# A change to a kernel

A Trainium2 kernel in Tile. Each change is traced through the code before it is run; then its result is given, and at the end why.

## The inputs

From the reference program:

~~~python
D_MODEL = 1024
BATCH = 1
SEQ = 512
DEPTH = 1
CTX_LEN = 256
GRID_W = 64
EPS = 1e-6
MIX_WIDTH = D_MODEL
GLA_WIDTH = MIX_WIDTH // 2
DIFF_WIDTH = MIX_WIDTH - GLA_WIDTH
GLA_HEADS = 4
GLA_DV = GLA_WIDTH // GLA_HEADS
GLA_DK = GLA_DV // 2
GLA_QK = GLA_HEADS * GLA_DK
GLA_GATE_RANK = 16
GLA_GATE_NORM = 16.0
GLA_CHUNK = 64
DIFF_HEADS = 4
DIFF_DV = DIFF_WIDTH // DIFF_HEADS
DIFF_DH = DIFF_DV // 2
ROPE_BASE = 10000.0
ROPE_AXIS_DIM = DIFF_DH // 2
Q_BLOCK = 128
FFN_HIDDEN = ((8 * D_MODEL // 3 + 255) // 256) * 256
IN_SIZES = (GLA_QK, GLA_QK, GLA_WIDTH, GLA_WIDTH, 2 * GLA_GATE_RANK, DIFF_WIDTH, DIFF_WIDTH, DIFF_WIDTH)
W_IN_COLS = sum(IN_SIZES)
CHUNK = 64
D_FF = 2816
A_HEADS = 8
A_HEAD_DIM = 64
A_Q_W = A_HEADS * A_HEAD_DIM
IDX_HEADS = 8
IDX_DIM = 64
TOPK_MAX = 256
B_HEADS = 8
QK_NOPE = 64
QK_ROPE = 32
V_DIM = 64
Q_LORA = 384
KV_LORA = 256
B_V_W = B_HEADS * V_DIM
ROPE_THETA = 10000.0
NUM_BUCKETS = 32
MAX_DISTANCE = 128
IN_COLS = sum(IN_SIZES_2)
def setup_inputs(seed=0):
    out = dict(first_inputs(seed))
    for name, value in second_inputs(seed + 1).items():
        if name != "x":
            out[name + "_2"] = value
    return out
def setup_inputs(seed=0):
    import zlib
    import numpy as np
    out = dict(_drawn_inputs(seed))
    spreads = {}
    factors = {'b_mod': 3.929,
     'norm1_g': 8.0,
     'gla_gate_bias': 8.0,
     'gla_norm_g': 8.0,
     'diff_q_norm_g': 8.0,
     'diff_k_norm_g': 8.0,
     'diff_lambda_q': 8.0,
     'diff_lambda_k': 8.0,
     'diff_norm_g': 36.022,
     'norm2_g': 8.0,
     'b_ada_2': 4.072,
     'g_ffn1_2': 8.0,
     'g_mix_2': 7.828,
     'g_cq_2': 8.0,
     'w_uq_2': 3.414,
     'g_ckv_2': 8.0,
     'w_uk_2': 3.861,
     'rel_bias_2': 20.722,
     'g_ffn2_2': 7.447}
    for name, (base, spread) in spreads.items():
        noise = np.random.default_rng([zlib.crc32(name.encode()), seed]).standard_normal(out[name].shape)
        drawn = base * np.exp(spread * noise) if base else spread * noise
        out[name] = __import__('jax').numpy.asarray(drawn.astype(out[name].dtype))
    for name, factor in factors.items():
        out[name] = (out[name] * factor).astype(out[name].dtype)
    return out
~~~

## The kernel

This version passes the check below. Parts that the changes do not touch are left out, as marked.

~~~python
from contextlib import ExitStack
from itertools import islice
import numpy as np
import concourse.bass as bass
import concourse.tile as tile
from concourse import mybir
from concourse._compat import with_exitstack
F32 = mybir.dt.float32
F32R = mybir.dt.float32r
BF16 = mybir.dt.bfloat16
I32 = mybir.dt.int32
U8 = mybir.dt.uint8
AF = mybir.ActivationFunctionType
ALU = mybir.AluOpType
AX = mybir.AxisListType
NT = 512
NCX = 256
KD = 8
EPS = 1e-6
BIG = 1.0e30
TAKEN = -3.0e38
LEVELS = (64, 32, 16, 8, 4, 2, 1)
GROUPS = ((0, 5), (5, 5), (10, 5), (15, 7))
NHID = 22
NA, NE, ND = 14, 4, 20
PG, PB, PC = 2, 4, 2
def _bucket_steps():
    n_at = list(range(0, 8)) + [8, 12, 16, 23, 32, 46, 64, 91]
    order, steps = [15], [-float(1 << 30)]
    for b in range(14, -1, -1):
        order.append(b)
        steps.append(-(n_at[b + 1] - 1.0))
    for b in range(1, 16):
        order.append(16 + b)
        steps.append(float(n_at[b]))
    return order, steps
# ... lines 37 to 45 left out
    row, col = (t // 64).astype(np.float32), (t % 64).astype(np.float32)
# ... lines 47 to 74 left out
_CONST_A = ("ident", "perm", "dmask", "freq", "steps", "q4mask")
def _feat(v):
    v = np.asarray(v)
    v = v.reshape(v.shape[:-1] + (v.shape[-1] // 128, 128))
    return np.moveaxis(v, -1, 0)
def _rows(w, kt):
    w = np.asarray(w)
    m = w.shape[1] // 128
    return np.ascontiguousarray(w.reshape(kt, 128, m, 128).transpose(2, 1, 0, 3)).reshape(m, 128, kt * 128)
def _modw(w):
    w = np.asarray(w)
    n = w.shape[1] // 1024
    return np.ascontiguousarray(w.reshape(8, 128, n, 8, 4, 32).transpose(2, 0, 1, 4, 3, 5)).reshape(n, 8, 128, 1024)
_SMALLS = (
# ... lines 89 to 92 left out
def pack(inp):
# ... lines 94 to 97 left out
    sm = {}
# ... lines 99 to 101 left out
        sm[a] = _feat(g[b][0])
# ... lines 103 to 111 left out
    order, _ = _bucket_steps()
# ... lines 113 to 118 left out
    sm["rb"] = np.tile(rb, (4, 1))
    sm["rb_prev"] = np.tile(rp, (4, 1))
# ... lines 121 to 135 left out
    out["w_gd"] = np.ascontiguousarray(np.tile(gd.reshape(8, 128, 32).transpose(1, 0, 2), (1, 1, 4))).reshape(128, 1024)
    def tokw(v, per):
        kt, n = v.shape[0] // 128, v.shape[1]
        return np.ascontiguousarray(v.reshape(kt // per, per, 128, n).transpose(0, 2, 1, 3)).reshape(kt // per, 128, per * n)
# ... lines 140 to 147 left out
    def ffn(a, b, name):
        t = _rows(a, 8)
        out[name + "_in"] = np.ascontiguousarray(t.reshape(2, NHID, 128, 1024).transpose(1, 2, 0, 3)).reshape(NHID, 128, 2048)
        for i, (k0, n) in enumerate(GROUPS):
            out[f"{name}_out{i}"] = _rows(b[k0 * 128:(k0 + n) * 128], n)
# ... lines 153 to 170 left out
def kernel_body(ctx: ExitStack, tc: tile.TileContext, A: dict, out: bass.AP, dbg=None):
    nc = tc.nc
    V, SC, PE, GP = nc.vector, nc.scalar, nc.tensor, nc.gpsimd
    const = ctx.enter_context(tc.tile_pool(name="const", bufs=1))
    sp = ctx.enter_context(tc.tile_pool(name="s", bufs=1))
    sq_p = ctx.enter_context(tc.tile_pool(name="sq", bufs=5))
    wr = ctx.enter_context(tc.tile_pool(name="wr", bufs=3))
    wh = ctx.enter_context(tc.tile_pool(name="wh", bufs=8))
    wl = ctx.enter_context(tc.tile_pool(name="wl", bufs=8))
    dram = ctx.enter_context(tc.tile_pool(name="dram", bufs=1, space=bass.MemoryType.DRAM))
    tiny = ctx.enter_context(tc.tile_pool(name="tiny", bufs=10))
    ps_p = ctx.enter_context(tc.tile_pool(name="ps", bufs=1, space=bass.MemoryType.PSUM))
    def S(name, dt=F32):
        return sp.tile([128, 1024], dt, tag="a", name=name, bufs=NA)
    def E(name, dt=F32):
        return sp.tile([128, 1024], dt, tag="e", name=name, bufs=NE)
    def D(name, dt=F32):
        return sp.tile([128, 1024], dt, tag="d", name=name, bufs=ND)
    def SQ(name):
        return sq_p.tile([128, 256], F32, tag="sq", name=name)
    def T(name, n=4, dt=F32):
        t = tiny.tile([128, 16], dt, tag="t", name=name)
        return t[:, :n]
    def M(name, n=8):
        t = tiny.tile([128, 16], F32, tag="m", name=name, bufs=8)
        return t[:, :n]
    def G(name="g"):
        return ps_p.tile([128, 512], F32, tag="g", name=name, bufs=PG)
    def B(name="a"):
        return ps_p.tile([128, 512], F32, tag="b", name=name, bufs=PB)
    def C(name="c"):
        return ps_p.tile([128, 512], F32, tag="c", name=name, bufs=PC)
    def see(name, ap):
        if dbg is not None and name in dbg:
            nc.sync.dma_start(out=dbg[name], in_=ap)
    c3 = const.tile([128, 24], F32, name="c3")
    nc.sync.dma_start(out=c3, in_=A["c3"])
    widths = {"ident": 128, "perm": 128, "dmask": 32, "freq": 16, "steps": 1, "q4mask": 32}
    ca = const.tile([128, sum(widths.values())], F32, name="ca")
# ... lines 210 to 214 left out
    ident = cs["ident"]
    smalls = const.tile([128, sum(w for _, w in _SMALLS)], F32, name="smalls")
    sm, o = {}, 0
    for n, w in _SMALLS:
        sm[n] = smalls[:, o:o + w]
        o += w
    xs = []
    def x_tiles(src, queue):
        xs[:] = [D(f"x{i}") for i in range(4)]
        for i in range(4):
            queue.dma_start(out=xs[i], in_=src[:, 2 * i:2 * i + 2, :])
    def xk(k):
        return xs[k // 2][:, (k % 2) * 512:(k % 2) * 512 + 512]
    nc.sync.dma_start(out=smalls, in_=A["smalls"])
    x_tiles(A["xT"], nc.sync)
    cT = [S(f"cT{i}") for i in range(2)]
    for i in range(2):
        nc.sync.dma_start(out=cT[i], in_=A["ctxT"][:, 4 * i:4 * i + 4, :])
    wm = {}
    def load_mod0(q):
        for kp in range(4):
            wm[q, kp] = S("wm")
            nc.sync.dma_start(out=wm[q, kp], in_=A["w_mod0"][q, kp])
    load_mod0(0)
    ones = const.tile([128, 128], F32, name="ones")
    V.memset(ones, 1.0)
    csil = const.tile([128, 24], F32, name="csil")
    SC.activation(csil, c3, AF.Silu)
    modx = const.tile([128, 48], F32, name="modx")
    modc = const.tile([128, 16], F32, name="modc")
    mod2 = const.tile([128, 72], F32, name="mod2")
    def mod_raw(src):
        raw = wr.tile([128, 1024], F32, tag="raw", name="raw")
        nc.sync.dma_start(out=raw, in_=src)
        return raw
    def mod_close(ps, dst, bias):
        t = SQ("modt")
        q8 = lambda a: a.rearrange("p (q r) -> p q r", r=32)
        V.tensor_tensor(q8(t), q8(ps), cs["dmask"].unsqueeze(1).to_broadcast([128, 8, 32]), op=ALU.mult)
        r = T("modr", 8)
        V.tensor_reduce(r, q8(t), axis=AX.X, op=ALU.add)
        V.tensor_tensor(dst, r, bias, op=ALU.add)
    def mod_mm(p, lhsT, src, first, last):
        for g in range(4):
            PE.matmul(p[32 * g:32 * g + 32, :256], lhsT=lhsT, rhs=src[:, 256 * g:256 * g + 256],
                      start=first, stop=last, tile_position=(0, 32 * g))
    def mod_vec(src, ci, dst, bias, pool=False, late=0):
        acc = D("macc")
        for k in range(KD):
# ... lines 264 to 274 left out
        for _ in range(late):
# ... lines 276 to 279 left out
    class Pieces:
        def __init__(self, tiles, width):
            self.tiles, self.width = tiles, width
        def __getitem__(self, key):
            i = key[1].start // self.width
            o = i * self.width
            return self.tiles[i][:, key[1].start - o:key[1].stop - o]
    def split_w(raw, n, eng=None):
        hi = wh.tile([128, 512], F32R, tag="hi", name="hi")
        lo = wl.tile([128, 512], F32R, tag="lo", name="lo")
        SC.copy(hi[:, :n], raw)
        (eng or V).tensor_tensor(lo[:, :n], raw, hi[:, :n].bitcast(F32), op=ALU.subtract)
        return hi, lo
    def load_raw(src, n):
        raw = wr.tile([128, 1024], F32, tag="raw", name="raw")
        nc.sync.dma_start(out=raw[:, :n], in_=src)
        return raw
    def load_w(src, n, eng=None, width=512, raw=None):
        raw = load_raw(src, n) if raw is None else raw
        ts = [split_w(raw[:, o:min(o + width, n)], min(width, n - o), eng) for o in range(0, n, width)]
        return tuple(Pieces(t, width) for t in zip(*ts))
    def mm3(ps, whi, wlo, xh, xl, first, last):
        PE.matmul(ps, lhsT=whi, rhs=xh, start=first, stop=False)
        PE.matmul(ps, lhsT=whi, rhs=xl, start=False, stop=False)
        PE.matmul(ps, lhsT=wlo, rhs=xh, start=False, stop=last)
    def mul(w, kt, ps, f, ks=None):
        hi, lo = w
        for k in ks or range(kt):
            c = slice(k * 128, k * 128 + 128)
            xh, xl = f(k)
            mm3(ps, hi[:, c], lo[:, c], xh, xl, k == 0, k == kt - 1)
    def half(f, hf):
        return lambda k: tuple(a[:, hf * 256:hf * 256 + 256] for a in f(k))
    def proj(src, kt, jobs, eng=None):
        w = load_w(src, kt * 128, eng)
        for ps, f in jobs:
            mul(w, kt, ps, f)
    def proj_halves(srcs, kt, outs, f):
        ws = [load_w(s, kt * 128) for s in srcs]
        for hf in range(2):
            for k in range(kt):
                c = slice(k * 128, k * 128 + 128)
                xh, xl = f(hf)(k)
                for (hi, lo), ps in zip(ws, outs):
                    mm3(ps[:, hf * 256:hf * 256 + 256], hi[:, c], lo[:, c], xh, xl, k == 0, k == kt - 1)
    lates = []
    def proj_tok(src, kt, per, n, toks, raw=None):
# ... lines 327 to 342 left out
    def emit(*gens):
        for g in gens:
            for _ in g:
                pass
    def chain(*gens):
        for g in gens:
            yield from g
    def step(g, n):
        for _ in islice(g, n):
            pass
    def pipeline(units, fill=None, n=0):
        live, units = [], iter(units)
        while True:
# ... lines 356 to 364 left out
            if fill is not None:
                step(fill, n)
    def split(dst_hi, dst_lo, src):
        SC.copy(dst_hi, src)
        V.tensor_tensor(dst_lo, src, dst_hi.bitcast(F32), op=ALU.subtract)
    def rsq_cols(s, n, inv):
        h, y, t = T("rsh", n), T("rsy", n), T("rst", n)
        V.tensor_scalar(h, s, 0.5 * inv, 0.5 * EPS, op0=ALU.mult, op1=ALU.add)
        V.tensor_scalar(y.bitcast(I32), h.bitcast(I32), -0.5, 1593268703.0 - 2147483648.0, op0=ALU.mult, op1=ALU.add)
        for _ in range(3):
            for i in range(n):
                c = slice(i, i + 1)
                V.scalar_tensor_tensor(t[:, c], y[:, c], h[:, c], y[:, c], op0=ALU.mult, op1=ALU.mult)
            V.scalar_tensor_tensor(y, t, 1.5, y, op0=ALU.subtract, op1=ALU.mult)
        return y
    def rsq(v, n):
        y, t = T("rsy", n), T("rst", n)
        V.tensor_scalar(y.bitcast(I32), v.bitcast(I32), -0.5, 1597463007.0, op0=ALU.mult, op1=ALU.add)
        for _ in range(3):
            V.scalar_tensor_tensor(t, y, -0.5, y, op0=ALU.mult, op1=ALU.mult)
            V.tensor_tensor(t, t, v, op=ALU.mult)
            V.scalar_tensor_tensor(y, t, 1.5, y, op0=ALU.add, op1=ALU.mult)
        return y
    def add_square(acc, hf, k):
        t = SQ("nsq") if k else acc
        SC.activation(t, xh_(hf)(k), AF.Square)
        if k:
            V.tensor_tensor(acc, acc, t, op=ALU.add)
    def norm_factor(acc):
        ps = C("nps")
        for t in range(2):
            PE.matmul(ps[:, t:t + 1], lhsT=acc[:, t * 128:t * 128 + 128], rhs=ones[:, 0:1], start=True, stop=True)
        y = rsq_cols(ps[:, 0:2], 2, 1.0 / 1024)
        dg = SQ("ndg")
        V.tensor_tensor(dg.rearrange("p (t i) -> p t i", t=2), ident.unsqueeze(1).to_broadcast([128, 2, 128]),
                        y.unsqueeze(2).to_broadcast([128, 2, 128]), op=ALU.mult)
        pr = C("nbc")
        PE.matmul(pr[:, :256], lhsT=ones, rhs=dg, start=True, stop=True)
        return pr[:, :256]
    def modulated(ks, src, r, gs, sh, dst):
        for k in ks:
            hi, lo, *t = dst(k)
            t = t[0] if t else SQ("mt")
            V.scalar_tensor_tensor(t, src(k), gs[:, k:k + 1], r, op0=ALU.mult, op1=ALU.mult)
            SC.activation(hi, t, AF.Identity, bias=sh[:, k:k + 1])
            V.scalar_tensor_tensor(lo, t, sh[:, k:k + 1], hi.bitcast(F32), op0=ALU.add, op1=ALU.subtract)
    def gains(g, scale, name):
        t = const.tile([128, 8], F32, name=name)
        V.scalar_tensor_tensor(t, scale, 1.0, g, op0=ALU.add, op1=ALU.mult)
        return t
    def pair(t):
        return t[:, 0:512], t[:, 512:1024]
    def xh_(hf):
        return lambda k: xk(k)[:, hf * 256:hf * 256 + 256]
    def norm_x(g, scale, sh, name):
        h, gs = [], []
        def go(hf, acc):
            if not h:
                gs.append(gains(g, scale, name))
                h.extend(D(f"h{k}", F32R) for k in range(KD))
            r = norm_factor(acc)
            modulated(range(KD), xh_(hf), r, gs[0], sh, half(lambda k: pair(h[k]), hf))
        return (lambda k: pair(h[k])), go
    def add_out(ps, m, gate, hf=None):
        x = xk(m) if hf is None else xh_(hf)(m)
        V.scalar_tensor_tensor(x, ps, gate[:, m:m + 1], x, op0=ALU.mult, op1=ALU.add)
    def out_gemm(srcs, kt, f2, gate, after, halves=False, fill=0, last=None):
        if not halves:
# ... lines 433 to 437 left out
            for m in ms:
                if m < 2:
                    ps = two[m][1]
                else:
                    ps, w = B("dn"), load_w(srcs[m], kt * 128)
                    if m == KD - 1 and last is not None:
                        last()
                    mul(w, kt, ps, f2(None))
                add_out(ps, m, gate)
                if m > 1:
                    for _ in range(fill):
                        bg()
        else:
            ws = [load_w(srcs[m], kt * 128) for m in range(4)]
            pss = [B("dn") for _ in range(4)]
            for hf in range(2):
                for m in range(4):
                    mul(ws[m], kt, pss[m][:, hf * 256:hf * 256 + 256], f2(hf))
            for m in range(4):
                add_out(pss[m], m, gate)
        if after is not None:
            ms = range(4, KD)
            ws = [load_w(srcs[m], kt * 128) for m in ms]
            accs = [SQ("nacc") for _ in range(2)]
            for m in range(4):
                for hf in range(2):
                    add_square(accs[hf], hf, m)
            for hf in range(2):
                for m, w in zip(ms, ws):
                    ps = B("dn")
                    mul(w, kt, ps[:, :256], f2(hf))
                    add_out(ps[:, :256], m, gate, hf)
                    add_square(accs[hf], hf, m)
                after(hf, accs[hf])
    def by_half(f):
        return lambda hf: f if hf is None else half(f, hf)
    background = []
    def bg():
        while background:
            try:
                next(background[0])
                return
            except StopIteration:
                background.pop(0)
    def norm_f(g, scale, sh, name):
        N, tt, misc_ = {}, {}, []
        def go(hf, acc):
            if not misc_:
                misc_.append(gains(g, scale, name))
                dsh = const.tile([128, 4], F32, name=name + "d")
# ... lines 488 to 493 left out
            def dst(k):
                c = slice((k % 4) * 256, (k % 4) * 256 + 256)
                hi, lo = N[k // 4, hf]
                return hi[:, c], lo[:, c], tt[k // 4, hf][:, c]
            modulated(range(KD), xh_(hf), r, misc_[0], sh, dst)
        def combine():
            dsh = misc_[1]
            c = lambda j: slice(j * 256, j * 256 + 256)
            t11, t12, t21, t22 = tt[0, 0], tt[0, 1], tt[1, 0], tt[1, 1]
            def done(key, t, eng):
                hi, lo = N[key] = [S("hs", F32R) for _ in range(2)]
                SC.copy(hi, t)
                eng.tensor_tensor(lo, t, hi.bitcast(F32), op=ALU.subtract)
            V.tensor_tensor(t11, t12, t11, op=ALU.subtract)
            done("s1", t11, GP)
            for j in range(4):
                V.scalar_tensor_tensor(t12[:, c(j)], t22[:, c(j)], dsh[:, j:j + 1], t12[:, c(j)], op0=ALU.add, op1=ALU.subtract)
            for j in range(4):
                V.scalar_tensor_tensor(t22[:, c(j)], t22[:, c(j)], sh[:, 4 + j:5 + j], t11[:, c(j)], op0=ALU.add, op1=ALU.subtract)
            done("s2", t22, V)
            done("s3", t12, GP)
            for j in range(4):
                V.scalar_tensor_tensor(t21[:, c(j)], t21[:, c(j)], sh[:, 4 + j:5 + j], t22[:, c(j)], op0=ALU.add, op1=ALU.subtract)
            done("s4", t21, V)
        def f(hf):
            def at_(k):
                c = slice((k % 4) * 256, (k % 4) * 256 + 256)
                return tuple(a[:, c] for a in N[k // 4, hf])
            return at_
        return (N, f, combine), go
    def ffn(name, h, gate, after, fill=1, before=None):
        N, f, combine = h
        src = lambda i, x: A[name + "_in"][i][:, x * 1024:x * 1024 + 1024]
        def prep(i):
            a, b, n = S("wga"), S("wup"), S("wsum")
            nc.sync.dma_start(out=b, in_=src(i, 1))
            nc.sync.dma_start(out=a, in_=src(i, 0))
            q0, q1 = slice(0, 512), slice(512, 1024)
            GP.tensor_tensor(n[:, q0], b[:, q0], b[:, q1], op=ALU.add)
            GP.tensor_tensor(n[:, q1], n[:, q0], a[:, q0], op=ALU.subtract)
            GP.tensor_tensor(b[:, q0], a[:, q0], b[:, q0], op=ALU.subtract)
            eng = lambda x: GP if i == 2 and x in ('s3', 's4', 'a22') else None
            w = {x: split_w(t, 512, eng(x)) for x, t in (("a11", a[:, q0]), ("a12", a[:, q1]))}
            GP.tensor_tensor(a[:, q0], a[:, q1], n[:, q1], op=ALU.subtract)
            for x, t in (("s1", n[:, q0]), ("s2", n[:, q1]), ("s3", b[:, q0]), ("s4", a[:, q0]), ("a22", b[:, q1])):
                w[x] = split_w(t, 512, eng(x))
            return w
        def part(ps, w, key):
            (hi, lo), (xh, xl) = w, N[key]
            for k in range(4):
                cw, cx = slice(k * 128, k * 128 + 128), slice(k * 256, k * 256 + 256)
                mm3(ps, hi[:, cw], lo[:, cw], xh[:, cx], xl[:, cx], k == 0, k == 3)
        def seven(w):
            X, Y, W, Z = G("p15"), B("p24"), G("p63"), B("p7")
# ... lines 548 to 551 left out
            part(ps[0], w["a11"], (0, 0))
            SC.copy(c21, ps[0])
            part(ps[1], w["a12"], (1, 0))
            add(c11, c21, ps[1])
# ... lines 556 to 569 left out
        def close(u, g_, up):
            V.tensor_tensor(u[:, 0:512], g_, up, op=ALU.mult)
            hd = D("hid", F32R)
            SC.copy(hd[:, 0:512], u[:, 0:512])
            GP.tensor_tensor(hd[:, 512:1024], u[:, 0:512], hd[:, 0:512].bitcast(F32), op=ALU.subtract)
            return hd
        ps = [(B("gate"), B("up")) for _ in range(2)]
        proj_halves([src(i, x) for i in range(2) for x in range(2)], KD, [p for q in ps for p in q], f)
        ws = {2: prep(2)}
        combine()
        hid, gi = [], 0
        for pgt, pup in ps:
            u = E("u")
            SC.activation(u[:, 0:512], pgt, AF.Silu)
            hid.append(close(u, u[:, 0:512], pup))
        for i in range(2, NHID):
            hid.append(seven(ws.pop(i)))
            k0, n = GROUPS[gi]
            more = lambda: ws.__setitem__(i + 1, prep(i + 1))
            if i + 1 < k0 + n:
                more()
            if i > 4 and i + 1 < k0 + n:
                bg()
            if i + 1 == NHID and before is not None:
                before()
            if i + 1 == k0 + n:
                out_gemm(A[f"{name}_out{gi}"], n, by_half(lambda k: pair(hid[k])), gate, after if i + 1 == NHID else None,
                         fill=fill, last=more)
                hid, gi = [], gi + 1
    gs_c = const.tile([128, 8], F32, name="gs_c")
    gs_1 = const.tile([128, 8], F32, name="gs_1")
    hx = [D(f"hx{k}", F32R) for k in range(KD)]
    hcp = [D(f"hc{k}", F32R) for k in range(4)]
    hx_k = lambda k: pair(hx[k])
    def hc_k(k):
        b = (k % 2) * 512
        return hcp[k // 2][:, b:b + 256], hcp[k // 2][:, b + 256:b + 512]
    def squares(ts, width, names):
        a = names[0]
        for i, t in enumerate(ts):
            d = names[i] if i < len(names) else names[1 + (i - 1) % (len(names) - 1)]
            SC.activation(d, t, AF.Square)
            if i:
                V.tensor_tensor(a, a, d, op=ALU.add)
        w = 512
        while w >= width:
            V.tensor_tensor(a[:, 0:w], a[:, 0:w], a[:, w:2 * w], op=ALU.add)
            w //= 2
        return a
    def rms(a, n, bank):
        ps = G("nps")
        for t in range(n):
            PE.matmul(ps[:, t:t + 1], lhsT=a[:, t * 128:t * 128 + 128], rhs=ones[:, 0:1], start=True, stop=True)
        y = rsq_cols(ps[:, 0:n], n, 1.0 / 1024)
        dg = S("ndg")[:, 0:n * 128]
        V.tensor_tensor(dg.rearrange("p (t i) -> p t i", t=n), ident.unsqueeze(1).to_broadcast([128, n, 128]),
                        y.unsqueeze(2).to_broadcast([128, n, 128]), op=ALU.mult)
        pr = bank("nbc")[:, 0:n * 128]
        PE.matmul(pr, lhsT=ones, rhs=dg, start=True, stop=True)
        return pr
    pr = rms(squares(xs, 512, [E("sq0") for _ in range(4)]), 4, C)
    prc = rms(squares(cT, 256, [S("sqc") for _ in range(2)]), 2, C)
    for t in xs:
        q = t.rearrange("p (k i) -> p k i", i=512)
        V.tensor_tensor(q, q, pr.unsqueeze(1).to_broadcast([128, 2, 512]), op=ALU.mult)
    rc = SQ("rc")
    SC.copy(rc, prc)
    for t in cT:
        q = t.rearrange("p (k i) -> p k i", i=256)
        GP.tensor_tensor(q, q, rc.unsqueeze(1).to_broadcast([128, 4, 256]), op=ALU.mult)
    first_w = []
    for src in (A["w_gd"], A["w_fm"][0], A["w_fm"][1]):
        first_w.append(E("fw"))
        nc.sync.dma_start(out=first_w[-1], in_=src)
    load_mod0(1)
    first_w = [load_w(None, 1024, e, raw=raw) for e, raw in zip((GP, V, GP), first_w)]
    fx = [B() for _ in range(3)]
    fc = [C() for _ in range(2)]
    jobs = [(0, fx[0], hx_k), (0, fc[0][:, :NCX], hc_k), (1, fx[1], hx_k), (1, fc[1][:, :NCX], hc_k), (2, fx[2], hx_k)]
    def first_products(ks, js):
        for m, ps, f in js:
            mul(first_w[m], KD, ps, f, ks)
    def mod0(q):
        pm = G("modp")
        for kp in range(4):
            for g in range(4):
                k = 2 * kp + g // 2
                PE.matmul(pm[32 * g:32 * g + 2, 0:256], lhsT=csil[:, k:16:8], rhs=wm[q, kp][:, g * 256:g * 256 + 256],
                          start=kp == 0, stop=kp == 3, tile_position=(0, 32 * g))
        return pm
    pm = mod0(0)
    for q in range(4):
        row = S("mrow")
        if q < 2:
            load_mod0(q + 2)
        for g in range(4):
            (SC.copy if g % 2 else V.tensor_copy)(row[0:2, g * 256:g * 256 + 256], pm[32 * g:32 * g + 2, 0:256])
        if q == 3:
            gq_w = [wr.tile([128, 1024], F32, tag="raw", name="raw") for _ in range(3)]
            for t, src in zip(gq_w, (A["w_fm"][2], A["w_fm"][3], A["w_gv"][0])):
                V.tensor_copy(t[0:1, 0:1], row[0:1, 0:1])
                nc.sync.dma_start(out=t, in_=src)
        pt = G("mrT")
        for i in range(4):
            for par in range(2):
                PE.matmul(pt[:, 2 * i:2 * i + 2], lhsT=row[0:2, par * 512 + i * 128:par * 512 + i * 128 + 128],
                          rhs=ident[0:2, 0:2], start=par == 0, stop=par == 1)
        q2 = slice(q * 2, q * 2 + 2)
        v2 = lambda t: t.rearrange("p (v q) -> p v q", q=8)[:, :, q2]
        p4 = pt[:, 0:8].rearrange("p (v q c) -> p c v q", v=2, c=2)
        for ci, m, gs in ((0, modx[:, 0:16], gs_1), (1, modc, gs_c)):
            V.tensor_tensor(v2(m[:, 0:16]), p4[:, ci], v2(sm["b_mod"][:, 0:16]), op=ALU.add)
            V.scalar_tensor_tensor(gs[:, q2], m[:, 8 + q * 2:10 + q * 2], 1.0, sm["norm1_g"][:, q2], op0=ALU.add, op1=ALU.mult)
        ks = range(q * 2, q * 2 + 2)
        for k in ks:
            for j, (t, gs, m, (hi, lo)) in enumerate(((xk(k), gs_1, modx, hx_k(k)),
                                                      (cT[k // 4][:, (k % 4) * 256:(k % 4) * 256 + 256], gs_c, modc, hc_k(k)))):
                if (k + j) % 2:
                    SC.activation(t, t, AF.Identity, scale=gs[:, k:k + 1], bias=m[:, k:k + 1])
                else:
                    V.tensor_scalar(t, t, gs[:, k:k + 1], m[:, k:k + 1], op0=ALU.mult, op1=ALU.add)
                split(hi, lo, t)
        first_products(ks, jobs[:3])
        if q < 3:
            pm = mod0(q + 1)
        first_products(ks, jobs[3:])
    gup = S("gup")[:, 0:128]
    nc.scalar.dma_start(out=gup, in_=A["gate_up"])
    c4 = lambda t: t.rearrange("p (c i) -> p c i", i=128)
    gdn = S("gdn")
    SC.copy(gdn[:, 0:512], fx[0])
    SC.copy(gdn[:, 512:768], fc[0][:, :NCX])
    seg = S("seg")
    nc.scalar.dma_start(out=seg[:, 0:512], in_=A["const_seg"])
    V.memset(seg[:, 512:768], 1.0)
    nbias = const.tile([128, 4], F32, name="nbias")
    V.tensor_scalar(nbias, sm["gate_bias"], -1.0, None, op0=ALU.mult)
    ga = [S(f"ga{i}") for i in range(3)]
    gu = [S(f"gu{i}") for i in range(3)]
    for n, a in ((512, 0), (256, 512)):
        pss = [B("gt") for _ in range(4)]
        for zi, ps in enumerate(pss):
            r = slice(32 * zi, 32 * zi + 32)
            PE.matmul(ps[:, :n], lhsT=gup[r], rhs=gdn[r, a:a + n], start=True, stop=True, tile_position=(32 * zi, 0))
        for zi, ps in enumerate(pss):
            ti, c0 = (2, zi * 256) if a else (zi // 2, (zi % 2) * 512)
            SC.activation(gu[ti][:, c0:c0 + n], ps[:, :n], AF.Identity, scale=-1.0, bias=nbias[:, zi:zi + 1])
    for t, u in zip(ga, gu):
        V.tensor_scalar(t, u, 30.0, None, op0=ALU.min)
    for t in ga:
        SC.activation(t, t, AF.Exp)
    for t in ga:
        SC.activation(t, t, AF.Ln, bias=1.0)
    for t, u in zip(ga, gu):
        V.tensor_tensor(u, u, t, op=ALU.max)
    cf, eb, cec = S("cf"), S("eb"), S("cec")
    tb = const.tile([128, 8], F32, name="tb")
    for p in range(2):
        c = slice(p * 512, p * 512 + 512)
        V.tensor_tensor_scan(cf[:, c], seg[:, 0:512], gu[0][:, c], 0.0, op0=ALU.mult, op1=ALU.add)
        V.tensor_tensor_scan(eb[:, c], seg[:, 0:512], gu[1][:, c], 0.0, op0=ALU.mult, op1=ALU.add)
        for z in range(2):
            c = slice(z * 512 + p * 256, z * 512 + p * 256 + 256)
            V.tensor_tensor_scan(cec[:, c], seg[:, 512:768], gu[2][:, c], 0.0, op0=ALU.mult, op1=ALU.add)
    V.tensor_copy(tb, c4(eb)[:, :, 127])
    V.tensor_tensor(eb, eb, gu[1], op=ALU.subtract)
    V.tensor_tensor(cec[:, 512:1024], cec[:, 512:1024], gu[2][:, 512:1024], op=ALU.subtract)
    see("cf", cf)
    see("eb", eb)
    gq, gk, gkc = S("gq"), S("gk"), S("gkc")
    pc = G()
    mul(first_w[2], KD, pc[:, :NCX], hc_k)
    for m, ps in enumerate((fc[1], pc)):
        V.tensor_copy(gk[:, m * 512:m * 512 + 512], fx[1 + m])
        V.tensor_copy(gkc[:, m * 256:m * 256 + 256], ps[:, :NCX])
    for m in range(2):
        ps = B()
        mul(load_w(None, 1024, raw=gq_w[m]), KD, ps, hx_k)
        SC.activation(gq[:, m * 512:m * 512 + 512], ps, AF.Copy, scale=0.125)
    def tok_k(t):
        if t < 2:
            return lambda k: tuple(a[:, t * 128:t * 128 + 128] for a in hc_k(k))
        return lambda k: tuple(a[:, (t - 2) * 128:(t - 2) * 128 + 128] for a in hx_k(k))
    def tok_store(dst):
        def put(t):
            return lambda ps: SC.copy(dst[t // 2][:, (t % 2) * 512:(t % 2) * 512 + 512], ps)
        return [(tok_k(t), put(t)) for t in range(6)]
    gv = [S(f"gv{i}") for i in range(3)]
    vt = lambda t: gv[t // 2][:, (t % 2) * 512:(t % 2) * 512 + 512]
    tb_b = tb.unsqueeze(2).to_broadcast([128, 8, 128])
    cl_b = c4(cf)[:, :, 127:128].to_broadcast([128, 8, 128])
    dec = const.tile([128, 16], F32, name="dec")
    SC.activation(dec[:, 0:8], c4(cf)[:, :, 127], AF.Exp, scale=-1.0 / 16)
    SC.activation(dec[:, 8:16], tb, AF.Exp, scale=-1.0 / 16)
    st = []
    def state(srcs, prev, a, dst):
        kk = S("ktok")
        ps = B("kT")
        i = 0
        for k_ap, _ in srcs:
            for p in range(2):
                PE.transpose(ps[:, i * 128:i * 128 + 128], k_ap(p), ident)
                i += 1
        SC.copy(kk[:, :i * 128], ps[:, :i * 128])
        ps = B("st")
        for p in range(2):
            for j, (_, v_ap) in enumerate(srcs):
                PE.matmul(ps[:, p * 256:p * 256 + 256], lhsT=kk[:, (2 * j + p) * 128:(2 * j + p) * 128 + 128],
                          rhs=v_ap[:, p * 256:p * 256 + 256], start=j == 0, stop=j == len(srcs) - 1)
        for p in range(2):
            for e in range(2):
                r = slice(64 * e, 64 * e + 64)
                s_ap = ps[r, p * 256 + e * 128:p * 256 + e * 128 + 128]
                d_ap = dst[r, p * 128:p * 128 + 128]
                if prev is None:
                    SC.copy(d_ap, s_ap)
                else:
                    V.scalar_tensor_tensor(d_ap, prev[r, p * 128:p * 128 + 128], a(p)[r], s_ap, op0=ALU.mult, op1=ALU.add)
    def states():
        st.extend(S(f"st{z}") for z in range(2))
        orders = ([0, 1, 2, 3], [3, 2, 1, 0])
        w = S("kec")
        for p in range(2):
            c = slice(p * 256, p * 256 + 256)
            V.tensor_scalar(w[:, c], cec[:, c], -1.0, cec[:, p * 256 + 255:p * 256 + 256], op0=ALU.mult, op1=ALU.add)
        SC.activation(w[:, 0:512], w[:, 0:512], AF.Exp, scale=-1.0 / 16)
        SC.activation(w[:, 512:1024], cec[:, 512:1024], AF.Exp, scale=-1.0 / 16)
        for z in range(2):
            c = slice(z * 512, z * 512 + 512)
            V.tensor_tensor(w[:, c], gkc[:, 0:512], w[:, c], op=ALU.mult)
        for z in range(2):
# ... lines 801 to 805 left out
        V.tensor_tensor(c4(kx[0]), cl_b, c4(cf), op=ALU.subtract)
        SC.activation(kx[0], kx[0], AF.Exp, scale=-1.0 / 16)
        SC.activation(kx[1], eb, AF.Exp, scale=-1.0 / 16)
# ... lines 809 to 818 left out
    lev = const.tile([128, 896], U8, name="lev")
# ... lines 820 to 822 left out
    at = [S(f"at{i}") for i in range(2)]
    def block(e, cp, i):
        j, p = divmod(i, 2)
        ch = 2 * cp + j
        return slice(64 * e, 64 * e + 64), slice(p * 512 + ch * 128, p * 512 + ch * 128 + 128), (p, ch)
    def level(li, h):
        if h:
            d4 = lambda t: t.rearrange("p (b u t) -> p b u t", u=2, t=h)
            nb = 1024 // (2 * h)
            qq, kk = E("dq"), E("dk")
            cm = d4(cf)[:, :, 0, h - 1:h].to_broadcast([128, nb, h])
            em = d4(eb)[:, :, 1, 0:1].to_broadcast([128, nb, h])
            V.tensor_tensor(d4(qq)[:, :, 1, :], d4(cf)[:, :, 1, :], cm, op=ALU.subtract)
            V.tensor_tensor(d4(qq)[:, :, 0, :], em, d4(eb)[:, :, 0, :], op=ALU.subtract)
            GP.tensor_tensor(d4(kk)[:, :, 0, :], cm, d4(cf)[:, :, 0, :], op=ALU.subtract)
            GP.tensor_tensor(d4(kk)[:, :, 1, :], d4(eb)[:, :, 1, :], em, op=ALU.subtract)
            SC.activation(qq, qq, AF.Exp, scale=-1.0 / 16)
            SC.activation(kk, kk, AF.Exp, scale=-1.0 / 16)
# ... lines 841 to 844 left out
        for cp in range(2):
            ps = [B("lev") for _ in range(2)]
            for i in range(4):
                for e in range(2):
                    r, c, _ = block(e, cp, i)
                    PE.matmul(ps[e][:, i * 128:i * 128 + 128], lhsT=kk[r, c], rhs=qq[r, c], start=True, stop=True)
            for e in range(2):
                d = at[cp][:, e * 512:e * 512 + 512]
                if li == 0:
                    SC.copy(d, ps[e])
                else:
                    m = lev[:, (li - 1) * 128:li * 128]
                    src = ps[e]
                    if h == 0:
                        src = S("dg")[:, 0:512]
                        SC.activation(src, ps[e], AF.Copy, scale=2.0)
                    V.copy_predicated(c4(d), m.unsqueeze(1).to_broadcast([128, 4, 128]), c4(src))
    def levels():
        for li, h in enumerate(LEVELS + (0,)):
            level(li, h)
            yield
    ogn = []
    def outputs():
        qf, qb = S("gqf"), S("gqb")
        SC.activation(qf, cf, AF.Exp, scale=-1.0 / 16)
        V.tensor_tensor(qf, qf, gq, op=ALU.mult)
        V.tensor_tensor(c4(qb), tb_b, c4(eb), op=ALU.subtract)
        SC.activation(qb, qb, AF.Exp, scale=-1.0 / 16)
        V.tensor_tensor(qb, qb, gq, op=ALU.mult)
        yield
        ogn.extend(S(f"ogn{i}") for i in range(2))
        for cp in range(2):
            pss = [B("go") for _ in range(2)]
            for i in range(4):
                for z, q in enumerate((qf, qb, None)):
                    for e in range(2):
                        r, q_c, (p, ch) = block(e, cp, i)
# ... lines 882 to 897 left out
    dng = const.tile([128, 2], F32, name="dng")
# ... lines 899 to 904 left out
    lam = const.tile([128, 4], F32, name="lam")
# ... lines 906 to 917 left out
    def normed(ps, which, t, scale2, dst_=None):
# ... lines 919 to 941 left out
        GP.tensor_tensor(g8(a2), g8(a), y.unsqueeze(2).to_broadcast([128, 8, 64]), op=ALU.mult)
        return a2
    def flip(a):
        pt = B("dnT")
        for hd in range(4):
            PE.transpose(pt[:, hd * 128:hd * 128 + 128], a[:, hd * 128:hd * 128 + 128], ident)
        return pt
# ... lines 949 to 953 left out
            def late():
                pt = flip(a)
                i = 2 if t < 2 else (t - 2) // 2
                for c in range(2):
                    r = rows(c)[0]
                    if t % 2 == 0:
                        K2[c][i] = D(f"k2{c}{i}", F32R)
                    d = K2[c][i].rearrange("p (h k) -> p h k", h=4)[:, :, (t % 2) * 128:(t % 2) * 128 + 128]
                    SC.copy(d[0:64], c4(pt[r]))
                    V.tensor_tensor(d[64:128], c4(pt[r]), d[0:64].bitcast(F32), op=ALU.subtract)
# ... lines 964 to 966 left out
    def put_q(t):
        def go(ps):
            if t % 2 == 0:
                qn.append(D("qn"))
            normed(ps, 0, t, 0.125, qn_t(t - 2))
        return go
    def stack_q(qt):
        pt = flip(qn_t(qt))
        Q = [S(f"q2{c}", F32R) for c in range(2)]
        for c in range(2):
            r = rows(c)[0]
            SC.copy(Q[c][0:64, 0:512], pt[r])
            SC.copy(Q[c][64:128, 0:512], pt[r])
            V.tensor_tensor(Q[c][0:64, 512:1024], pt[r], Q[c][0:64, 0:512].bitcast(F32), op=ALU.subtract)
        return Q
# ... lines 982 to 985 left out
    def gr_proj():
        gr.extend(S(f"gr{i}") for i in range(2))
        for m in range(4):
            ps = G()
            proj(A["w_fm"][4 + m], KD, [(ps, hx_k)], GP)
            SC.copy(gr[m // 2][:, (m % 2) * 512:(m % 2) * 512 + 512], ps)
            yield
    def mod_1(v, pool=False):
        return mod_vec(A["w_mod"][v], 0, modx[:, 16 + 8 * v:24 + 8 * v], sm["b_mod"][:, 16 + 8 * v:24 + 8 * v], pool, 1)
    mods = chain(*(mod_1(v, True) for v in range(4)))
    fill = chain(proj_tok(A["w_gv"], KD, 2, 512, tok_store(gv), gq_w[2]), proj_tok(A["w_dv"], KD, 2, 512, tok_store(dv)))
    for _ in levels():
# ... lines 998 to 1001 left out
    for _ in states():
# ... lines 1003 to 1007 left out
    for _ in outputs():
# ... lines 1009 to 1011 left out
    gmx, dmx = [{}, {}], [{}, {}]
    def tile_of(ts, q, x):
        if x not in ts[q // 2]:
            ts[q // 2][x] = D("mx", F32R)
        return ts[q // 2][x].rearrange("p (h i) -> p h i", h=4)[:, :, (q % 2) * 128:(q % 2) * 128 + 128]
    Qs, po_, fac_ = {}, {}, {}
    def unit(qt, hd):
        if hd == 0:
            if qt == 0:
                Qs[0] = stack_q(0)
            fac_[qt] = tiny.tile([128, 16], F32, tag="f", name="dfac", bufs=2)
# ... lines 1023 to 1079 left out
        pt = G("doT")
        for hd in range(4):
            PE.transpose(pt[:, hd * 128:hd * 128 + 128], od[:, hd * 128:hd * 128 + 128], ident)
        SC.activation(tile_of(dmx, qt, 0), c4(pt), AF.Copy, scale=dng[:, 0:1])
# ... lines 1084 to 1103 left out
    def mk(hf):
        def f(k):
            ts = gmx if k < 4 else dmx
            return tuple(ts[hf][x][:, (k % 4) * 256:(k % 4) * 256 + 256] for x in range(2))
        return f
    hpi = const.tile([128, 1], F32, name="hpi")
    crow = const.tile([128, 192], BF16, name="crow")
    first = const.tile([128, 2], F32, name="first")
    dl = const.tile([128, 8], F32, name="dl")
    co = const.tile([128, 3, 32], BF16, name="co")
# ... lines 1114 to 1141 left out
        SC.activation(cb, cb, AF.Sin, scale=-1.0, bias=hpi)
# ... lines 1143 to 1196 left out
    gt1, gt2, gt3 = (const.tile([128, 8], F32, name=f"hg{i}") for i in range(3))
    V.tensor_scalar(gt1, mod2[:, 16:24], 0.5, None, op0=ALU.mult)
    h2_k, go = norm_x(sm["g_mix"], mod2[:, 32:40], mod2[:, 24:32], "gs_4")
    def keep():
        for n, cols in (("rot2", ((0, 1024),)), ("rel", ((128, 256), (512, 1024)))):
            t = S(n)
            for a, b in cols:
                nc.scalar.dma_start(out=t[:, a:b], in_=tabs[n][:, a:b])
            tabs[n] = t
# ... lines 1206 to 1208 left out
    spill = dram.tile([128, KD, NT], F32, name="spill")
    for i in range(4):
        nc.scalar.dma_start(out=spill[:, 2 * i:2 * i + 2, :], in_=xs[i])
    def stack(ps, scale, hi_ap, lo_ap):
        SC.activation(hi_ap, ps, AF.Copy, scale=scale)
        V.scalar_tensor_tensor(lo_ap, ps, scale, hi_ap.bitcast(F32), op0=ALU.mult, op1=ALU.subtract)
# ... lines 1215 to 1223 left out
    ps = G()
# ... lines 1225 to 1227 left out
    ps = G()
    proj(A["w2"][5], KD, [(ps, h2_k)])
    SC.copy(misc[:, 0:512], ps)
    pt = C("mT")
# ... lines 1232 to 1235 left out
    wi = const.tile([128, 32], F32, name="wi")
# ... lines 1237 to 1276 left out
    def rotate(src, rws, dst):
        ps = C("rt")
        PE.matmul(ps, lhsT=cs["perm"], rhs=src, start=True, stop=True)
        t = E("rtt")
        V.tensor_tensor(t[rws, 0:512], ps[rws], rot2[rws, 512:1024], op=ALU.mult)
        V.tensor_tensor(t[rws, 512:1024], src[rws], rot2[rws, 0:512], op=ALU.mult)
        V.tensor_tensor(dst, t[rws, 0:512], t[rws, 512:1024], op=ALU.add)
# ... lines 1284 to 1319 left out
    def lat_proj(src, kt, f2):
        w = load_w(src, kt * 128)
        ps = G("lp")
        for hf in range(2):
            mul(w, kt, ps[:, hf * 256:hf * 256 + 256], f2(hf))
        return ps
# ... lines 1326 to 1350 left out
        kp = E("kp")
# ... lines 1352 to 1374 left out
        ps = G()
# ... lines 1376 to 1379 left out
    def gates():
        for m in range(KD):
            sigs[m] = S("sig")
            for z in range(2):
                ps = G("gl")
                proj(A["w2"][11 + 8 * z + m], KD, [(ps, h2_k)], GP if m < 4 else None)
                SC.activation(sigs[m][:, z * 512:z * 512 + 512], ps, AF.Tanh, scale=0.5)
                yield
    pick, qap, gate = select(), qa_proj(), gates()
    for i, _ in enumerate(latents()):
# ... lines 1390 to 1393 left out
    def softmax(ps, e, pool):
        mx = M("mx")
        V.tensor_reduce(mx[:, 0:1], ps, axis=AX.X, op=ALU.max, negate=True)
        SC.activation(e, ps, AF.Exp, bias=mx[:, 0:1], accum_out=mx[:, 2:3])
        V.reciprocal(mx[:, 3:4], mx[:, 2:3])
        if pool:
            GP.tensor_tensor(e, e, mx[:, 3:4].to_broadcast([128, e.shape[1]]), op=ALU.mult)
        else:
            V.tensor_scalar(e, e, mx[:, 3:4], None, op0=ALU.mult)
# ... lines 1403 to 1405 left out
        ps = [B("bs") for _ in range(2)]
# ... lines 1407 to 1436 left out
    def mix_fill():
        some = islice(gate, 6)
        for i in range(19):
            step(pick, 2)
            if i % 3 == 2:
                step(some, 1)
            yield
# ... lines 1444 to 1453 left out
        ps = [B("as") for _ in range(2)]
# ... lines 1455 to 1498 left out
    def spread(n, gap):
        for i in range(99):
            if i % gap == 0 and i // gap < n:
                step(gate, 1)
            yield
# ... lines 1504 to 1526 left out
        ts = [D("yo") for _ in range(2)]
# ... lines 1528 to 1540 left out
def kernel(**inputs):
    import concourse.bacc as bacc
    from concourse.bass_utils import run_bass_kernel_spmd
    arrays = {f"in_{k}_dram": v for k, v in pack(inputs).items()}
    nc = bacc.Bacc("TRN2", target_bir_lowering=False, num_devices=1)
    aps = {k[3:-5]: nc.dram_tensor(k, v.shape, mybir.dt.from_np(v.dtype), kind="ExternalInput").ap() for k, v in arrays.items()}
    out = nc.dram_tensor("out_0_dram", (KD, 128, NT), F32, kind="ExternalOutput").ap()
    with tile.TileContext(nc) as tc:
        kernel_body(tc, aps, out)
    r = run_bass_kernel_spmd(nc, [arrays], core_ids=[0])
    y = r.results[0]["out_0_dram"]
    return np.ascontiguousarray(y.reshape(1, KD * 128, NT).transpose(0, 2, 1))
~~~

## The check

Each version is built for the chip and then run in the instruction-level simulator with its race detector on. The run must end, and the outputs must be finite and agree with the reference within bounds. A version can fail by a data race, a semaphore race, a deadlock, NaN or inf, wrong values, a read of memory that it has not written, or a refusal by the build. The simulator fills memory that was never written with NaN and refuses most reads of bytes that still belong to an earlier tile. Tile gives a tile its slot at its first write; tiles of one tag take their slots in the order in which the code first writes them, while other ready work may be reordered; a deadlock over slots is found when the kernel is built.

## Change 1, to the kernel above

~~~diff
--- before.py
+++ after.py
@@ -604,16 +604,16 @@
     def hc_k(k):
         b = (k % 2) * 512
         return hcp[k // 2][:, b:b + 256], hcp[k // 2][:, b + 256:b + 512]
-    def squares(ts, width, names):
+    def squares(ts, width, names, eng):
         a = names[0]
         for i, t in enumerate(ts):
             d = names[i] if i < len(names) else names[1 + (i - 1) % (len(names) - 1)]
             SC.activation(d, t, AF.Square)
             if i:
-                V.tensor_tensor(a, a, d, op=ALU.add)
+                eng.tensor_tensor(a, a, d, op=ALU.add)
         w = 512
         while w >= width:
-            V.tensor_tensor(a[:, 0:w], a[:, 0:w], a[:, w:2 * w], op=ALU.add)
+            eng.tensor_tensor(a[:, 0:w], a[:, 0:w], a[:, w:2 * w], op=ALU.add)
             w //= 2
         return a
     def rms(a, n, bank):
@@ -627,16 +627,45 @@
         pr = bank("nbc")[:, 0:n * 128]
         PE.matmul(pr, lhsT=ones, rhs=dg, start=True, stop=True)
         return pr
-    pr = rms(squares(xs, 512, [E("sq0") for _ in range(4)]), 4, C)
-    prc = rms(squares(cT, 256, [S("sqc") for _ in range(2)]), 2, C)
-    for t in xs:
-        q = t.rearrange("p (k i) -> p k i", i=512)
-        V.tensor_tensor(q, q, pr.unsqueeze(1).to_broadcast([128, 2, 512]), op=ALU.mult)
+    def mod0(q):
+        pm = G("modp")
+        for k in range(KD):
+            for g in range(4):
+                o = (k % 2) * 512 + g * 128
+                PE.matmul(pm[32 * g:32 * g + 2, 0:128], lhsT=csil[:, k:16:8], rhs=wm[q, k // 2][:, o:o + 128],
+                          start=k == 0, stop=k == KD - 1, tile_position=(0, 32 * g))
+        row = SQ("mrow")
+        for g in range(4):
+            (SC.copy if g % 2 else V.tensor_copy)(row[32 * g:32 * g + 2, 0:128], pm[32 * g:32 * g + 2, 0:128])
+        return row
+    def mod0_gs(q, row):
+        pt = G("mrT")
+        for i in range(4):
+            r = slice(32 * i, 32 * i + 2)
+            PE.transpose(pt[:, 2 * i:2 * i + 2], row[r, 0:128], ident[r, 32 * i:32 * i + 2])
+        q2 = slice(q * 2, q * 2 + 2)
+        v2 = lambda t: t.rearrange("p (v q) -> p v q", q=8)[:, :, q2]
+        p4 = pt[:, 0:8].rearrange("p (v q c) -> p c v q", v=2, c=2)
+        for ci, m, gs in ((0, modx[:, 0:16], gs_1), (1, modc, gs_c)):
+            V.tensor_tensor(v2(m[:, 0:16]), p4[:, ci], v2(sm["b_mod"][:, 0:16]), op=ALU.add)
+            V.scalar_tensor_tensor(gs[:, q2], m[:, 8 + q * 2:10 + q * 2], 1.0, sm["norm1_g"][:, q2], op0=ALU.add, op1=ALU.mult)
+    def first_norm(k):
+        for t, r, gs, m, (hi, lo), eng in ((xk(k), pr, gs_1, modx, hx_k(k), V),
+                                           (cT[k // 4][:, (k % 4) * 256:(k % 4) * 256 + 256], rc, gs_c, modc, hc_k(k), V)):
+            eng.scalar_tensor_tensor(t, t, gs[:, k:k + 1], r, op0=ALU.mult, op1=ALU.mult)
+            SC.activation(hi, t, AF.Identity, bias=m[:, k:k + 1])
+            V.scalar_tensor_tensor(lo, t, m[:, k:k + 1], hi.bitcast(F32), op0=ALU.add, op1=ALU.subtract)
+    def first_products(q, js):
+        for m, ps, f in js:
+            mul(first_w[m], KD, ps, f, range(q * 2, q * 2 + 2))
+    sqx = squares(xs, 512, [E("sq0") for _ in range(4)], V)
+    sqc = squares(cT, 256, [S("sqc") for _ in range(2)], GP)
+    pr = rms(sqx, 4, C)
+    prc = rms(sqc, 2, C)
     rc = SQ("rc")
     SC.copy(rc, prc)
-    for t in cT:
-        q = t.rearrange("p (k i) -> p k i", i=256)
-        GP.tensor_tensor(q, q, rc.unsqueeze(1).to_broadcast([128, 4, 256]), op=ALU.mult)
+    row = mod0(0)
+    mod0_gs(0, row)
     first_w = []
     for src in (A["w_gd"], A["w_fm"][0], A["w_fm"][1]):
         first_w.append(E("fw"))
@@ -646,59 +675,29 @@
     fx = [B() for _ in range(3)]
     fc = [C() for _ in range(2)]
     jobs = [(0, fx[0], hx_k), (0, fc[0][:, :NCX], hc_k), (1, fx[1], hx_k), (1, fc[1][:, :NCX], hc_k), (2, fx[2], hx_k)]
-    def first_products(ks, js):
-        for m, ps, f in js:
-            mul(first_w[m], KD, ps, f, ks)
-    def mod0(q):
-        pm = G("modp")
-        for kp in range(4):
-            for g in range(4):
-                k = 2 * kp + g // 2
-                PE.matmul(pm[32 * g:32 * g + 2, 0:256], lhsT=csil[:, k:16:8], rhs=wm[q, kp][:, g * 256:g * 256 + 256],
-                          start=kp == 0, stop=kp == 3, tile_position=(0, 32 * g))
-        return pm
-    pm = mod0(0)
     for q in range(4):
-        row = S("mrow")
         if q < 2:
             load_mod0(q + 2)
-        for g in range(4):
-            (SC.copy if g % 2 else V.tensor_copy)(row[0:2, g * 256:g * 256 + 256], pm[32 * g:32 * g + 2, 0:256])
-        if q == 3:
+        for k in range(q * 2, q * 2 + 2):
+            first_norm(k)
+        if q < 3:
+            row = mod0(q + 1)
+        if q == 2:
             gq_w = [wr.tile([128, 1024], F32, tag="raw", name="raw") for _ in range(3)]
             for t, src in zip(gq_w, (A["w_fm"][2], A["w_fm"][3], A["w_gv"][0])):
                 V.tensor_copy(t[0:1, 0:1], row[0:1, 0:1])
                 nc.sync.dma_start(out=t, in_=src)
-        pt = G("mrT")
-        for i in range(4):
-            for par in range(2):
-                PE.matmul(pt[:, 2 * i:2 * i + 2], lhsT=row[0:2, par * 512 + i * 128:par * 512 + i * 128 + 128],
-                          rhs=ident[0:2, 0:2], start=par == 0, stop=par == 1)
-        q2 = slice(q * 2, q * 2 + 2)
-        v2 = lambda t: t.rearrange("p (v q) -> p v q", q=8)[:, :, q2]
-        p4 = pt[:, 0:8].rearrange("p (v q c) -> p c v q", v=2, c=2)
-        for ci, m, gs in ((0, modx[:, 0:16], gs_1), (1, modc, gs_c)):
-            V.tensor_tensor(v2(m[:, 0:16]), p4[:, ci], v2(sm["b_mod"][:, 0:16]), op=ALU.add)
-            V.scalar_tensor_tensor(gs[:, q2], m[:, 8 + q * 2:10 + q * 2], 1.0, sm["norm1_g"][:, q2], op0=ALU.add, op1=ALU.mult)
-        ks = range(q * 2, q * 2 + 2)
-        for k in ks:
-            for j, (t, gs, m, (hi, lo)) in enumerate(((xk(k), gs_1, modx, hx_k(k)),
-                                                      (cT[k // 4][:, (k % 4) * 256:(k % 4) * 256 + 256], gs_c, modc, hc_k(k)))):
-                if (k + j) % 2:
-                    SC.activation(t, t, AF.Identity, scale=gs[:, k:k + 1], bias=m[:, k:k + 1])
-                else:
-                    V.tensor_scalar(t, t, gs[:, k:k + 1], m[:, k:k + 1], op0=ALU.mult, op1=ALU.add)
-                split(hi, lo, t)
-        first_products(ks, jobs[:3])
+        first_products(q, jobs[:3])
         if q < 3:
-            pm = mod0(q + 1)
-        first_products(ks, jobs[3:])
-    gup = S("gup")[:, 0:128]
+            mod0_gs(q + 1, row)
+        first_products(q, jobs[3:])
+    gup, gups = S("gup")[:, 0:128], S("gups", F32R)
     nc.scalar.dma_start(out=gup, in_=A["gate_up"])
+    split(gups[:, 0:128], gups[:, 128:256], gup)
     c4 = lambda t: t.rearrange("p (c i) -> p c i", i=128)
-    gdn = S("gdn")
-    SC.copy(gdn[:, 0:512], fx[0])
-    SC.copy(gdn[:, 512:768], fc[0][:, :NCX])
+    gdn = [S("gdn", F32R) for _ in range(2)]
+    for ps, a, n in ((fx[0], 0, 512), (fc[0], 512, NCX)):
+        split(gdn[0][:, a:a + n], gdn[1][:, a:a + n], ps[:, :n])
     seg = S("seg")
     nc.scalar.dma_start(out=seg[:, 0:512], in_=A["const_seg"])
     V.memset(seg[:, 512:768], 1.0)
@@ -710,7 +709,9 @@
         pss = [B("gt") for _ in range(4)]
         for zi, ps in enumerate(pss):
             r = slice(32 * zi, 32 * zi + 32)
-            PE.matmul(ps[:, :n], lhsT=gup[r], rhs=gdn[r, a:a + n], start=True, stop=True, tile_position=(32 * zi, 0))
+            for i, (u, v) in enumerate(((0, 0), (0, 1), (1, 0))):
+                PE.matmul(ps[:, :n], lhsT=gups[r, u * 128:u * 128 + 128], rhs=gdn[v][r, a:a + n],
+                          start=i == 0, stop=i == 2, tile_position=(32 * zi, 0))
         for zi, ps in enumerate(pss):
             ti, c0 = (2, zi * 256) if a else (zi // 2, (zi % 2) * 512)
             SC.activation(gu[ti][:, c0:c0 + n], ps[:, :n], AF.Identity, scale=-1.0, bias=nbias[:, zi:zi + 1])
~~~

### Trace

1. The diff, hunk by hunk.
- `squares` takes `eng`; its adds run on V for `xs` and on GP for `cT` (tags `e`, `a`).
- The in-place multiplies of `xs` and `cT` by the norm factor go. `pr` (tag `c`, PSUM) and `rc` (tag `sq`) are read later instead.
- New `mod0`: 32 matmuls into `pm` (tag `g`), then copies into `row = SQ("mrow")`.
- New `mod0_gs`: four `PE.transpose` into `pt` (tag `g`).
- New `first_norm`, and `first_products(q, js)`.
- The loop over `q` is reordered; `gq_w` is loaded at `q == 2`.
- `gup` and `gdn` become F32R hi/lo pairs (tag `a`, two tiles more), with three matmuls per gate block.

2. `squares` on GP. `SC.activation(d, t, AF.Square)` writes both `sqc` tiles whole, then GP adds SBUF to SBUF. For width 256 the folds are w=512 (0:512 += 512:1024) and w=256; both ranges are written. GP touches no PSUM here. For `xs`, V takes one fold at w=512. Names are 4 and 2 long, so no name is reused. Closed.

3. `mod0` columns. The old code put g in 0..3 at k = 2kp + g//2, columns g*256, so each k owns 512 columns at (k%2)*512. The new `o = (k % 2) * 512 + g * 128` gives k=0, g=0: 0; k=3, g=2: 768 in `wm[q, 1]`; k=7, g=3: 896..1024 in `wm[q, 3]`. All k are now summed in PSUM by start at k=0 and stop at k=7. The old code summed the two parities in the `mrT` matmuls instead. Outputs for g lie at partitions 32g..32g+2, different quadrants of one bank, and the Trainium skill's PSUM page keeps zero regions per quadrant, so one group's start does not clear another's bits. These are column tiles with full K=128 rows, which may share a bank. The sums are right.

4. `row`. The copies read `pm[32g:32g+2, 0:128]` and write `row` at the same partitions, columns 0:128. Only those eight partitions are read later: `row[r, 0:128]`, and `row[0:1, 0:1]` for the `gq_w` marker. No unwritten byte is read.

5. `mod0_gs` values. `ident[r, 32 * i:32 * i + 2]` with r = 32i..32i+2 is a 2x2 identity for i=0 and for i=3 (partitions 96,97, columns 96,97). Output `pt[:, 2i:2i+2]` is the block's 128 features by two vectors, the shape the old code left there, and `p4` reads it unchanged. Values would be right.

6. `mod0_gs` placement on the array. Do the four transposes share a row tile? The operands start at partitions 0, 32, 64 and 96, with K=2. The Trainium skill's TensorE page takes the row of a tile position from where the operands start in SBUF, so these are row tiles 0, 32, 64 and 96. Each output covers all 128 partitions of one tile, `pt`: one bank, four quadrants, columns 0:2, 2:4, 4:6, 6:8. The old matmuls all read `row[0:2, ...]`, one row tile, so they were in no such position.

7. Does anything order those four writes? They are four consecutive TensorE instructions to disjoint columns; no instruction of another engine lies between them, and none reads the result of another. Tile gives two TensorE instructions queue order only. Issue order does not settle it: matmuls on different row groups run concurrently, starting about 4 ns apart. The Trainium skill's PSUM page says two TensorE writes from different row tiles into one bank and quadrant collide, and that software must keep them apart; disjoint columns do not help. The unchanged gate loop writes its row tiles 32*zi into four separate `B("gt")` tiles, and `level` uses `ps[e]` per 64-row half. `mod0_gs` puts all four in one bank. The suspicion stands: a PSUM bank conflict, at `mod0_gs(0, row)` and at each later call.

8. Operand legality of the transpose. No `tile_position` is passed, although the base is 96 for i=3; `mod_mm` and the gate matmuls pass one. Whether the builder infers a base of 96 is not shown, so this remains a possible refusal and not a finding.

9. Slots of tag `c` (2). `pr` takes one until the last `first_norm`, k=7, reads it. `prc` leaves after `SC.copy(rc, prc)`, and `fc[0]` takes that slot. `fc[1]`, first written in `jobs[3:]` at q=0, must wait for `pr`. Is that a cycle? `first_norm(7)` needs `gs` from `mod0_gs(3)`, which needs `mod0(3)` and `wm[3, *]`; none of these reads or follows `fc[1]` by data. The `jobs[:3]` products touch `fx[0]`, `fc[0]` and `fx[1]` only. Other ready PE work may be put ahead of the blocked product, and no later `c` tile is needed before it. No cycle appears.

10. Other slots. Tag `sq` (5): `rc` and one or two rows at a time. Tag `g` (2): `pm`, then `pt`, each freed by its reader. Tag `a` (14) around the gates: gup, gups, two gdn, seg, three ga, three gu, cf, eb, cec make 14; `gq` follows when gup, whose readers are done, is released. `B` for `gt` behaves as before, each bank freed by its activation.

11. `first_norm` arithmetic. `t*gs*r`, then hi = t + shift in F32R, and lo = (t + shift) - hi. For q=0, k=0 and 1 use columns 0 and 1 of `gs_1`, written by `mod0_gs(0)`; for q=3, k=7 uses column 7, written by `mod0_gs(3)` at the end of q=2. V takes one PSUM tensor, `pr`, beside SBUF `t`. `hc` uses `rc` in SBUF. Closed.

12. Gate split. `split` reads PSUM `fx[0]` and `fc[0]` once per V instruction; it writes columns 0:512 and 512:768 of both gdn tiles before the matmuls. The pairs (0,0), (0,1), (1,0) omit only lo*lo. Each zi keeps its own tile and start at i=0. Sound.

13. Weighing. Values, shapes and slots hold. What remains is step 7: four row tiles writing one bank and quadrants with only queue order between them, which is present on every schedule. The possible refusal of base 96 (step 8) would come earlier but rests on unseen builder behaviour. The forecast is a reported PSUM bank conflict among the `mrT` transposes.

Verdict before the run: it fails with a data race (chance of passing: 17 in 100).

### Result

The version failed with a data race.

~~~text
PsumBankConflict: PSUM bank conflict (core 0): PE WRITE(mrT_237) and the earlier PE WRITE(mrT_237) both use PSUM bank 1, partitions 0-31, and nothing orders them: the earlier instruction is PE instruction #41 and engine PE is only synchronized with PE instructions through #40. PSUM collision: two Tensor Engine matmuls from different row tiles (stationary operands at SBUF partitions 0 and 32, tiling mode 32x128) write the same PSUM bank quadrant (partitions 0-127 and 0-127) without ordering. The PE array runs different row tiles of one tiling mode concurrently; on trn2 this is NRT error 1004 (PSUM_COLLISION) at 4 or more fp32 columns per matmul and silently wrong sums at 1-2 columns.
Prior Instruction I-238 :  PE Matmult wait:S[DVE_49]>=42 out=[dt.float32@mrT_237_set:[[512, 128], [1, 2]]] in=[dt.float32@ca_83_set:[[337, 2], [1, 2]], dt.float32@mrow_232_set:[[256, 2], [1, 128]]] start_tensor_calc=True stop_tensor_calc=True is_transpose=True tile_size=(32, 128) tile_position=(0, 0)  update:S[PE_49]++1
Current Instruction I-239 :  PE Matmult wait:S[Activation_49]>=13 out=[dt.float32@mrT_237_set+2:[[512, 128], [1, 2]]] in=[dt.float32@ca_83_set+10816:[[337, 2], [1, 2]], dt.float32@mrow_232_set+8192:[[256, 2], [1, 128]]] start_tensor_calc=True stop_tensor_calc=True is_transpose=True tile_size=(32, 128) tile_position=(32, 0)  update:S[PE_49]++1
~~~

## Trying a fix

Step 7 found it: instructions I-238 and I-239 are the transposes of `mod0_gs` for i=0 and i=1, tile positions (0, 0) and (32, 0), both into mrT_237, bank 1. All four sources need one row tile, so `mod0` must gather `row` at partitions 0:2.

~~~diff
--- before.py
+++ after.py
@@ -635,13 +635,12 @@
                 PE.matmul(pm[32 * g:32 * g + 2, 0:128], lhsT=csil[:, k:16:8], rhs=wm[q, k // 2][:, o:o + 128],
                           start=k == 0, stop=k == KD - 1, tile_position=(0, 32 * g))
-        row = SQ("mrow")
+        row = S("mrow")
         for g in range(4):
-            (SC.copy if g % 2 else V.tensor_copy)(row[32 * g:32 * g + 2, 0:128], pm[32 * g:32 * g + 2, 0:128])
+            (SC.copy if g % 2 else V.tensor_copy)(row[0:2, g * 128:g * 128 + 128], pm[32 * g:32 * g + 2, 0:128])
         return row
     def mod0_gs(q, row):
         pt = G("mrT")
         for i in range(4):
-            r = slice(32 * i, 32 * i + 2)
-            PE.transpose(pt[:, 2 * i:2 * i + 2], row[r, 0:128], ident[r, 32 * i:32 * i + 2])
+            PE.transpose(pt[:, 2 * i:2 * i + 2], row[0:2, i * 128:i * 128 + 128], ident[0:2, 0:2])
         q2 = slice(q * 2, q * 2 + 2)
         v2 = lambda t: t.rearrange("p (v q) -> p v q", q=8)[:, :, q2]
~~~

All four transposes now read partitions 0:2, one row tile, where queue order suffices; every byte read is written. The row needs 512 columns, so it moves to tag `a`. Up to the first `mrow` that tag counts 11 tiles of 14; the next four loads need one slot, which `mod0(0)` frees, so no cycle appears. The main risk is a second fault hidden by the first, perhaps in the F32R gate products. Chance of passing: 85 in 100.

The patched version passed the check.

The patch cures the fault: the four transposes share one row tile, so queue order is enough, and the run ended with right values. It was not run on a chip. "must gather" is too strong: four separate tiles, as in the gate loop, would also keep the row tiles apart. It gives up the row's place in tag `sq` for a slot of tag `a`. The feared second fault in the F32R products did not show.

## Why change 1 failed

The deciding rule stands in the Trainium skill's PSUM page: TensorE writes from different row tiles may not meet in one bank and quadrant at the same time, and software must keep them apart. The old kernel's `mrT` matmuls all read `row[0:2, ...]`, one row tile, which protected them.

Results on a chip could be harmed: the message and the PSUM page give silently wrong sums at 1-2 columns, and each of these transposes writes two. Not run on a chip.

The trace in hindsight. The forecast was right, and steps 6 and 7 decided it. Step 5's "Values would be right" holds for the indices only; step 7 overrides it. The result settles part of step 8's doubt: the build took the transposes and inferred `tile_position=(32, 0)` for i=1; i=3, at base 96, is not named. The slot counts of steps 9 and 10 fit a build that reached the simulator; step 10's fourteen tag `a` tiles recount as 1+1+2+1+3+3+3. Its next tile is named wrongly: the code first writes `gk`, then `gkc`, and only then `gq`, which harms nothing. Step 9's release order leans on the scheduler, which is not printed; the patched version keeps those `c` tiles and passed. Step 7 calls the gate loop unchanged, which is false: the diff gives each of its blocks three matmuls, while its four separate `B("gt")` tiles stay as they were. The forecast does not rest on that word.

To carry over. When a change spreads the SBUF operands of several matmuls or transposes over different row tiles, such as those at partitions 0, 32, 64 and 96, check that no two of them from different row tiles of one tiling mode write one PSUM bank and quadrant without a wait or an explicit drain that orders them, because queue order does not keep different row tiles of one tiling mode apart.
